# A change to a kernel

A Trainium2 kernel in Tile for eight cores. Each change is traced through the code before it is run; then its result is given, and at the end why.

## The inputs

From the reference program:

~~~python
D_MODEL = 1024
BATCH = 1
SEQ = 1024
DEPTH = 1
D_MIX = D_MODEL
SB_HEADS = 8
HEAD_DIM = 64
SB_WIDTH = SB_HEADS * HEAD_DIM
CONV_GROUPS = 8
CONV_WIDTH = D_MIX - SB_WIDTH
CONV_K = 3
SB_BLOCK = 128
N_KEYS = 128
N_EXPERTS = N_KEYS * N_KEYS
PEER_HEADS = 8
PEER_DK = 256
D_HALF = PEER_DK // 2
PEER_TOPK = 16
PEER_CHUNK = 128
EPS = 1e-6
kernel_name = "hymba_sb_conv_peer_block"
_drawn_inputs = setup_float32
def setup_float32(seed: int = 0) -> dict:
    key = jax.random.key(0)
    ks = jax.random.split(key, 14)
    f32 = jnp.float32
    nrm = lambda k, shape, s: jax.random.normal(k, shape, f32) * s
    gain = lambda k, shape: 1.0 + 0.02 * jax.random.normal(k, shape, f32)
    return {
        "x": jax.random.normal(ks[0], (BATCH, SEQ, D_MODEL), f32),
        "mix_norm_g": gain(ks[1], (DEPTH, D_MODEL)),
        "w_in": nrm(ks[2], (DEPTH, D_MODEL, 3 * SB_WIDTH + 3 * CONV_WIDTH), D_MODEL ** -0.5),
        "conv_w": nrm(ks[3], (DEPTH, CONV_K, CONV_WIDTH), 0.5),
        "conv_b": nrm(ks[4], (DEPTH, CONV_WIDTH), 0.02),
        "attn_out_g": gain(ks[5], (DEPTH, SB_WIDTH)),
        "conv_out_g": gain(ks[6], (DEPTH, CONV_WIDTH)),
        "w_out": nrm(ks[7], (DEPTH, D_MIX, D_MODEL), D_MIX ** -0.5),
        "ffn_norm_g": gain(ks[8], (DEPTH, D_MODEL)),
        "peer_wq": nrm(ks[9], (DEPTH, D_MODEL, PEER_HEADS * PEER_DK), D_MODEL ** -0.5),
        "peer_keys": nrm(ks[10], (DEPTH, 2, PEER_HEADS, N_KEYS, D_HALF), D_HALF ** -0.5),
        "peer_u": nrm(ks[11], (DEPTH, N_EXPERTS, D_MODEL), D_MODEL ** -0.5),
        "peer_v": nrm(ks[12], (DEPTH, N_EXPERTS, D_MODEL), 0.5),
        "final_norm_g": gain(ks[13], (D_MODEL,)),
    }
def setup_float32(seed=0):
    import zlib
    import numpy as np
    out = dict(_drawn_inputs(seed))
    spreads = {}
    factors = {}
    for name, (base, spread) in spreads.items():
        noise = np.random.default_rng([zlib.crc32(name.encode()), seed]).standard_normal(out[name].shape)
        drawn = base * np.exp(spread * noise) if base else spread * noise
        out[name] = __import__('jax').numpy.asarray(drawn.astype(out[name].dtype))
    for name, factor in factors.items():
        out[name] = (out[name] * factor).astype(out[name].dtype)
    return out
def setup_inputs():
    return {k: jnp.asarray(v).astype(jnp.bfloat16) for k, v in setup_float32(0).items()}
~~~

## The kernel

This version passes the check below. Lines that stand in the diff are not repeated here, as marked.

~~~python
import concourse.bass as bass
from concourse import mybir
ACT = mybir.ActivationFunctionType
OP = mybir.AluOpType
BF = mybir.dt.bfloat16
F32 = mybir.dt.float32
I32 = mybir.dt.int32
AX = mybir.AxisListType
GROUPS = [list(range(8))]
def input_shard_spec():
    return {
        "peer_u": (None, ("core_a", "core_b", "hbm"), None),
        "peer_v": (None, ("core_a", "core_b", "hbm"), None),
    }
def kernel(tc, ins, outs):
    nc = tc.nc
    x_d = ins["x"][0]
    w_in_d = ins["w_in"][0]
    w_out_d = ins["w_out"][0]
    wq_d = ins["peer_wq"][0]
    keys_d = ins["peer_keys"][0]
    u_d = ins["peer_u"][0]
    v_d = ins["peer_v"][0]
    out_d = outs[0][0]
    pid = nc.sync.partition_id()
    def exchange(out_ap, in_ap, **pat):
        with tc.collective(replica_groups=GROUPS, shared_outs=[out_ap], sems=1) as cc:
            (recv,) = cc.sems
            inc = cc.remote_dma_broadcast_einops(out_ap, in_ap, remote_sem=recv, **pat)
            cc.wait_inc(recv, inc, acquire=[out_ap])
    pers_cm = tc.sbuf_pool(name="pers", bufs=1)
    pers = pers_cm.__enter__()
    ps_cm = tc.psum_pool(name="psum", bufs=1)
# ... lines 34 to 45 stand in the diff
    nc.gpsimd.iota(di[:], [[1, 128]], base=0, channel_multiplier=-1)
    df = tmp.tile([128, 128], F32, name="df")
    nc.vector.tensor_copy(df[:], di[:])
    ident = pers.tile([128, 128], BF, name="ident")
    nc.vector.tensor_single_scalar(ident[:], df[:], 0.0, op=OP.is_equal)
    cmask = pers.tile([128, 128], BF, name="cmask")
    nc.vector.tensor_single_scalar(cmask[:], df[:], 0.0, op=OP.is_gt)
    negL = pers.tile([128, 128], BF, name="negL")
    nc.vector.tensor_scalar(negL[:], df[:], 0.0, -1.0, op0=OP.is_le, op1=OP.mult)
    bad = pers.tile([128, 128], BF, name="bad")
    nc.vector.tensor_scalar(bad[:], df[:], 0.0, -1.0e30, op0=OP.is_le, op1=OP.mult)
    negones = pers.tile([128, 128], BF, name="negones")
    nc.vector.memset(negones[:], -1.0)
    ii = pers.tile([128, 128], I32, name="ii")
    nc.gpsimd.iota(ii[:], [[1, 128]], base=0, channel_multiplier=0)
    iob = pers.tile([128, 128], BF, name="iob")
    nc.vector.tensor_copy(iob[:], ii[:])
    half2 = pers.tile([128, 2], BF, name="half2")
    nc.vector.memset(half2[:], 0.0)
    nc.vector.memset(half2[0:64, 0:1], 1.0)
    nc.vector.memset(half2[64:128, 1:2], 1.0)
    qscale = pers.tile([128, 1], F32, name="qscale")
    nc.vector.memset(qscale[0:64, :], 0.125)
    nc.vector.memset(qscale[64:128, :], 1.0)
    mhalf = pers.tile([128, 1], F32, name="mhalf")
    nc.vector.memset(mhalf[:], -0.5)
    pair = pers.tile([128, 128], F32, name="pair")
    pr2 = tmp.tile([128, 128], F32, name="pr2")
    nc.vector.tensor_single_scalar(pair[:], df[:], 0.0, op=OP.is_equal)
    for off in (64.0, -64.0):
        nc.vector.tensor_single_scalar(pr2[:], df[:], off, op=OP.is_equal)
        nc.vector.tensor_tensor(out=pair[:], in0=pair[:], in1=pr2[:], op=OP.add)
    identf = pers.tile([128, 128], F32, name="identf")
    nc.vector.tensor_single_scalar(identf[:], df[:], 0.0, op=OP.is_equal)
    iot = pers.tile([128, 128, 16], BF, name="iot")
    nc.vector.tensor_copy(iot[:], iob[:].unsqueeze(2).to_broadcast([128, 128, 16]))
    pmi = tmp.tile([128, 64], I32, name="pmi")
    nc.gpsimd.iota(pmi[:], [[0, 64]], base=0, channel_multiplier=1)
    nc.vector.tensor_single_scalar(pmi[:], pmi[:], 15, op=OP.bitwise_and)
    pmf = tmp.tile([128, 64], F32, name="pmf")
    nc.vector.tensor_copy(pmf[:], pmi[:])
    iof = tmp.tile([128, 64], F32, name="iof")
    nc.vector.tensor_copy(iof[:], ii[:, 0:64])
    nc.vector.tensor_tensor(out=pmf[:], in0=iof[:], in1=pmf[:], op=OP.subtract)
    sel = pers.tile([128, 4, 64], BF, name="sel")
    for pp in range(4):
        nc.vector.tensor_single_scalar(sel[:, pp, :], pmf[:], 16.0 * pp, op=OP.is_equal)
    tmp_cm.__exit__(None, None, None)
    ut_cm = tc.sbuf_pool(name="utp", bufs=1, side="right")
    utp = ut_cm.__enter__()
    UT = utp.tile([128, 16, 8, 128], BF, name="UT")
    xn_all = [utp.tile([128, 8, 8, 64], BF, name=f"xn_all{h}") for h in range(2)]
    xnT = [pers.tile([128, 8, 64], BF, name=f"xnT{h}") for h in range(2)]
    x1 = [pers.tile([128, 512], F32, name=f"x1_{h}") for h in range(2)]
    keysT = pers.tile([128, 16, 128], BF, name="keysT")
    fg = pers.tile([128, 512], BF, name="fg")
    gT = pers.tile([128, 28], F32, name="gT")
    def rstd(ms, scale, rows):
        t = pers.tile([128, ms.shape[1]], F32, name="rs_t", tag="rs_t", bufs=4)
        r = pers.tile([128, ms.shape[1]], F32, name="rs_r", tag="rs_r", bufs=4)
        nc.vector.tensor_scalar(t[:rows], ms, scale, 1e-6, op0=OP.mult, op1=OP.add)
        nc.gpsimd.tensor_tensor(out=r[:rows], in0=t[:rows], in1=mhalf[:rows].to_broadcast([rows, ms.shape[1]]), op=OP.pow)
# ... lines 108 to 115 stand in the diff
    fa = fa_cm.__enter__()
    selr = fa.tile([4, 4, 128], F32, name="selr")
# ... lines 118 to 124 stand in the diff
    nc.vector.memset(graw[:], 0.0)
    wS = fa.tile([128, 8, 3, 2, 64], BF, name="wS")
    w_in_v = w_in_d.rearrange("(c p) (s f) -> p c s f", p=128, s=6)
    for n in range(4):
        load_x(n)
    nc.sync.dma_start(out=graw[0:8, :], in_=ins["mix_norm_g"][0].rearrange("(r f) -> r f", r=8))
    nc.sync.dma_start(out=graw[8:16, :], in_=ins["ffn_norm_g"][0].rearrange("(r f) -> r f", r=8))
    nc.sync.dma_start(out=graw[16:24, 0:64], in_=ins["attn_out_g"][0].rearrange("(r f) -> r f", r=8))
    nc.sync.dma_start(out=graw[16:24, 64:128], in_=ins["conv_out_g"][0].rearrange("(r f) -> r f", r=8))
    nc.sync.dma_start(out=graw[24:27, 64:128], in_=ins["conv_w"][0][:, bass.ds(pid * 64, 64)])
    nc.sync.dma_start(out=graw[27:28, 64:128], in_=ins["conv_b"][:, bass.ds(pid * 64, 64)])
    for s in (0, 3, 1, 4, 2, 5):
        nc.sync.dma_start(out=wS[:, :, s % 3, s // 3, :], in_=w_in_v[:, :, s, bass.ds(pid * 64, 64)])
    for n in range(4, 8):
        load_x(n)
# ... lines 140 to 168 stand in the diff
        tp = ut_tile()
        for c in range(8):
            nc.tensor.transpose(tp[:, c, :], ust[j][:, c * 128:(c + 1) * 128], ident[:])
        if j % 2:
            nc.scalar.copy(UT[:, j], tp[:])
        else:
            nc.vector.tensor_copy(UT[:, j], tp[:])
    def keys_group(q):
        tp = ut_tile()
# ... lines 178 to 226 stand in the diff
    u = fb.tile([128, 1026], BF, name="u")
    y = fb.tile([128, 1024], F32, name="y")
# ... lines 229 to 242 stand in the diff
            zp = mm_tile()
            nc.tensor.matmul(zp[:, 0:w], lhsT=kT[0:64, j * 128:(j + 1) * 128], rhs=qT[0:64, t0:t0 + w], start=True, stop=True)
            s_ = fb.tile([128, 512], BF, name=f"sp{h}_{j}")
            nc.scalar.activation(s_[:, 0:w], zp[:, 0:w], ACT.Softplus)
# ... lines 247 to 321 stand in the diff
    V = late.tile([128, 16, 1024], BF, name="V")
# ... lines 323 to 354 stand in the diff
    B4 = [128, 8, 16, 16]
    nc.vector.tensor_tensor(out=cand[:], in0=vov[:, :, 0, :].unsqueeze(3).to_broadcast(B4), in1=vov[:, :, 1, :].unsqueeze(2).to_broadcast(B4), op=OP.add)
# ... lines 357 to 398 stand in the diff
            nc.vector.tensor_tensor(out=o1[:], in0=iot[:], in1=col(0), op=OP.is_equal)
            nc.vector.tensor_tensor(out=o1[:], in0=o1[:], in1=col(2), op=OP.mult)
            for t4 in range(4):
                wp = w_tile([128, 4, 128])
                for k in range(4):
# ... lines 404 to 424 stand in the diff
            g3 = G[:, :, pc, :].rearrange("p j (r a) -> p j r a", r=8)
            nc.vector.tensor_tensor(out=g3, in0=g3, in1=wr[q][:, :, :, o:o + 16].rearrange("p r j a -> p j r a"), op=OP.mult)
            pb = tail.tile([128, 1024], BF, name="pb", tag="pb", bufs=2)
            for dh in range(2):
                dp = mm_tile()
                for j in range(16):
                    nc.tensor.matmul(dp[:], lhsT=G[:, j, pc, :], rhs=V[:, j, dh * 512:(dh + 1) * 512], start=(j == 0), stop=(j == 15))
                if dh == 0:
                    nc.scalar.copy(pb[:, 0:512], dp[:])
                else:
                    nc.vector.tensor_copy(pb[:, 512:1024], dp[:])
            rp = tail.tile([128, 1024], BF, name="rp", tag="rp", bufs=2)
            exchange(rp[:], pb[:], rearrange="R (S a) d -> S (R a) d")
            for dh in range(2):
                nc.tensor.matmul(F[64 * dh:64 * dh + 64, :], lhsT=sel[:, pp, :], rhs=rp[:, dh * 512:(dh + 1) * 512], start=(pp == 0), stop=(pp == 3))
        nc.vector.tensor_tensor(out=x1[h][:], in0=F[:], in1=x1[h][:], op=OP.add)
# ... lines 441 to 447 stand in the diff
        nc.vector.scalar_tensor_tensor(ob[:], x1[h][:], r3[:, 0:1], fg[:], op0=OP.mult, op1=OP.mult)
        og = tail.tile([128, 8, 512], BF, name="og", tag="og", bufs=2)
        exchange(og[:], ob[:], repeat="R p d -> S p R d")
        for dh in range(2):
# ... lines 452 to 456 stand in the diff
~~~

## The check

Each version is built for the chip and then run in the instruction-level simulator with its race detector on. The run must end, and the outputs must be finite and agree with the reference within bounds. A version can fail by a data race, a semaphore race, a deadlock, NaN or inf, wrong values, a read of memory that it has not written, or a refusal by the build. The simulator fills memory that was never written with NaN and refuses most reads of bytes that still belong to an earlier tile. Tile gives a tile its slot at its first write; tiles of one tag take their slots in the order in which the code first writes them, while other ready work may be reordered; a deadlock over slots is found when the kernel is built.

## Change 1, to the kernel above

~~~diff
--- before.py
+++ after.py
@@ -34,12 +34,14 @@
     ps = ps_cm.__enter__()
     def mm_tile(shape=(128, 512), dt=F32):
         return ps.tile(list(shape), dt, name="mm", tag="mm", bufs=3)
-    def tr_tile(shape=(128, 8, 128), dt=BF):
-        return ps.tile(list(shape), dt, name="tr", tag="tr", bufs=1)
     def ut_tile(shape=(128, 8, 128), dt=BF):
         return ps.tile(list(shape), dt, name="ut", tag="ut", bufs=2)
+    def av_tile(shape=(128, 512), dt=F32):
+        return ps.tile(list(shape), dt, name="av", tag="av", bufs=1)
     def w_tile(shape=(128, 512), dt=F32):
         return ps.tile(list(shape), dt, name="wps", tag="wps", bufs=2)
+    def after(inst, target):
+        tc.add_manual_dep(inst.ins, target.ins.name, mybir.DependencyInfo(mybir.DependencyClass.Sync, mybir.DependencyReason.DATA), reason="order")
     tmp_cm = tc.sbuf_pool(name="tmp", bufs=1)
     tmp = tmp_cm.__enter__()
     di = tmp.tile([128, 128], I32, name="di")
@@ -108,8 +110,10 @@
         return r
     mid_cm = tc.sbuf_pool(name="mid", bufs=1)
     mid = mid_cm.__enter__()
-    wq = mid.tile([128, 8, 2048], BF, name="wq")
-    wout = mid.tile([128, 8, 1024], BF, name="wout")
+    wq = mid.tile([128, 8, 2048], BF, name="wq", offset=0)
+    wout = mid.tile([128, 8, 1024], BF, name="wout", offset=32768)
+    us_cm = tc.sbuf_pool(name="ustp", bufs=1, side="right")
+    us = us_cm.__enter__()
     fc_cm = tc.sbuf_pool(name="frontC", bufs=1)
     fc = fc_cm.__enter__()
     fa_cm = tc.sbuf_pool(name="frontA", bufs=1)
@@ -118,7 +122,7 @@
     nc.vector.tensor_copy(selr[:], identf[0:4, 0:4].unsqueeze(2).to_broadcast([4, 4, 128]))
     xt = []
     def load_x(n):
-        t = fa.tile([128, 1024], BF, name="xt", tag="xt", bufs=8)
+        t = mid.tile([128, 1024], BF, name=f"xt{n}", offset=2048 * n)
         nc.sync.dma_start(out=t[:], in_=x_d[n * 128:(n + 1) * 128, :])
         xt.append(t)
     graw = fc.tile([28, 128], BF, name="graw")
@@ -140,29 +144,27 @@
     u_v = u_d.rearrange("(j e) d -> j e d", e=128)
     ust = []
     def load_u(j):
-        t = fc.tile([128, 1024], BF, name="ust", tag="ust", bufs=12)
+        t = us.tile([128, 1024], BF, name="ust", tag="ust", bufs=12)
         nc.sync.dma_start(out=t[:], in_=u_v[j])
         ust.append(t)
-    for j in range(8):
-        load_u(j)
     x_own = []
     for h in range(2):
         t = fc.tile([128, 512], BF, name=f"xown{h}")
         for dh in range(2):
             nc.sync.dma_start(out=t[64 * dh:64 * dh + 64, :], in_=x_d[bass.ds(pid * 64 + 512 * h, 64), dh * 512:(dh + 1) * 512])
         x_own.append(t)
+    for j in range(6):
+        load_u(j)
     nc.sync.dma_start(out=wout[0:64], in_=w_out_d[0:512, :].rearrange("(r p) d -> p r d", p=64))
     nc.sync.dma_start(out=wout[64:128], in_=w_out_d[512:1024, :].rearrange("(r p) d -> p r d", p=64))
-    for j in range(8, 12):
+    for j in range(6, 16):
         load_u(j)
-    kraw = fc.tile([128, 16, 128], BF, name="kraw")
+    kraw = us.tile([128, 16, 128], BF, name="kraw")
     for two in range(2):
         nc.sync.dma_start(out=kraw[:, two::2, :], in_=keys_d[two].rearrange("h n d -> n h d"))
-    for j in range(12, 16):
-        load_u(j)
     wq_v = wq_d.rearrange("(c p) n -> p c n", p=128)
-    for c in range(8):
-        nc.sync.dma_start(out=wq[:, c, :], in_=wq_v[:, c, :])
+    def load_wq(c, target):
+        after(nc.sync.dma_start(out=wq[:, c, :], in_=wq_v[:, c, :]), target)
     for dh in range(2):
         nc.sync.dma_start(out=fg[64 * dh:64 * dh + 64, :], in_=ins["final_norm_g"][dh * 512:(dh + 1) * 512].unsqueeze(0).to_broadcast([64, 512]))
     def ut_group(j):
@@ -178,49 +180,66 @@
         for k in range(8):
             nc.tensor.transpose(tp[:, k, :], kraw[:, q * 8 + k, :], ident[:])
         nc.vector.tensor_copy(keysT[:, q * 8:(q + 1) * 8, :], tp[:])
-    gps = tr_tile([128, 28])
+    ms_cm = tc.manual_schedule(engines={mybir.EngineType.PE})
+    ms_cm.__enter__()
+    def warm(n):
+        wt = av_tile()
+        for k in range(n):
+            nc.tensor.matmul(wt[:], lhsT=negones[:], rhs=wsrc[:], start=True, stop=True)
+    wsrc = fa.tile([128, 512], BF, name="wsrc")
+    nc.gpsimd.memset(wsrc[:], 0.0)
+    warm(10)
+    gps = ut_tile([128, 28])
     nc.tensor.transpose(gps[:], graw[:], ident[0:28, 0:28])
     nc.vector.tensor_copy(gT[:], gps[:])
     g_mix, g_ffn, g_out = gT[:, 0:8], gT[:, 8:16], gT[:, 16:24]
-    wSg = wS
     for c in range(8):
-        nc.vector.tensor_scalar(wSg[:, c], wS[:, c], g_mix[:, c:c + 1], None, op0=OP.mult)
-    xT = fa.tile([128, 8, 1024], BF, name="xT")
+        eng = nc.vector if c % 4 != 3 else nc.gpsimd
+        eng.tensor_scalar(wS[:, c], wS[:, c], g_mix[:, c:c + 1], None, op0=OP.mult)
+    xT = mid.tile([128, 8, 1024], BF, name="xT", offset=16384)
     pj = [fc.tile([128, 1024], BF, name=f"pj{g}") for g in range(3)]
-    rb = [None, None]
-    for th in range(2):
-        ss = fa.tile([128, 4], F32, name="ss", tag="ss", bufs=2)
-        for k in range(4):
-            n = 4 * th + k
-            tp = ut_tile()
-            for c in range(8):
-                nc.tensor.transpose(tp[:, c, :], xt[n][:, c * 128:(c + 1) * 128], ident[:])
-            nc.vector.tensor_copy(xT[:, :, n * 128:(n + 1) * 128], tp[:])
-            junk = fa.tile([128, 1024], BF, name="junk", tag="junk", bufs=2)
-            nc.scalar.activation(junk[:], xt[n][:], ACT.Square, accum_out=ss[:, k:k + 1])
-        r = rstd(ss[:], 1.0 / 1024, 128)
-        rTp = tr_tile([4, 128], F32)
+    ssq = [fa.tile([128, 4], F32, name=f"ss{th}") for th in range(2)]
+    rb = [fa.tile([128, 512], F32, name=f"rb{th}") for th in range(2)]
+    def xtr(n):
+        tp = ut_tile()
+        for c in range(8):
+            nc.tensor.transpose(tp[:, c, :], xt[n][:, c * 128:(c + 1) * 128], ident[:])
+        nc.vector.tensor_copy(xT[:, :, n * 128:(n + 1) * 128], tp[:])
+        junk = fa.tile([128, 1024], BF, name="junk", tag="junk", bufs=2)
+        nc.scalar.activation(junk[:], xt[n][:], ACT.Square, accum_out=ssq[n // 4][:, n % 4:n % 4 + 1])
+    def rows(th):
+        r = rstd(ssq[th][:], 1.0 / 1024, 128)
+        rTp = ut_tile([4, 128], F32)
         nc.tensor.transpose(rTp[:], r[:], identf[:])
         rTs = fa.tile([4, 128], F32, name="rTs", tag="rTs", bufs=2)
         nc.vector.tensor_copy(rTs[:], rTp[:])
         rbp = w_tile()
         for k in range(4):
             nc.tensor.matmul(rbp[:, k * 128:(k + 1) * 128], lhsT=selr[:, k, :], rhs=rTs[:], start=True, stop=True)
-        rb = fa.tile([128, 512], F32, name="rb", tag="rb", bufs=2)
-        nc.vector.tensor_copy(rb[:], rbp[:])
+        nc.scalar.copy(rb[th][:], rbp[:])
+    def proj(th, g, mid=None):
         sl = slice(th * 512, (th + 1) * 512)
-        for g in range(3):
-            p = mm_tile()
-            for c in range(8):
-                nc.tensor.matmul(p[:], lhsT=wSg[:, c, g].rearrange("p a b -> p (a b)"), rhs=xT[:, c, sl], start=(c == 0), stop=(c == 7))
-            nc.vector.scalar_tensor_tensor(pj[g][:, sl], p[:], qscale[:, 0:1] if g == 0 else 1.0, rb[:], op0=OP.mult, op1=OP.mult)
+        p = mm_tile()
+        for c in range(8):
+            nc.tensor.matmul(p[:], lhsT=wS[:, c, g].rearrange("p a b -> p (a b)"), rhs=xT[:, c, sl], start=(c == 0), stop=(c == 7))
+        nc.vector.scalar_tensor_tensor(pj[g][:, sl], p[:], qscale[:, 0:1] if g == 0 else 1.0, rb[th][:], op0=OP.mult, op1=OP.mult)
     vt = fc.tile([128, 8, 64], BF, name="vt")
-    vps = tr_tile([128, 8, 64])
-    for n in range(8):
-        nc.tensor.transpose(vps[:, n, :], pj[2][0:64, n * 128:(n + 1) * 128], ident[0:64, 0:64])
-    nc.vector.tensor_copy(vt[:], vps[:])
-    fa_cm.__exit__(None, None, None)
-    fb_cm = tc.sbuf_pool(name="frontB", bufs=1, reuse_waits="tile")
+    def vtr(th):
+        vps = ut_tile([128, 4, 64])
+        for k in range(4):
+            n = 4 * th + k
+            nc.tensor.transpose(vps[:, k, :], pj[2][0:64, n * 128:(n + 1) * 128], ident[0:64, 0:64])
+        nc.scalar.copy(vt[:, 4 * th:4 * th + 4, :], vps[:])
+    for n in range(4):
+        xtr(n)
+    rows(0)
+    warm(8)
+    for g in range(3):
+        proj(0, g)
+        if g < 2:
+            xtr(4 + 2 * g)
+            xtr(5 + 2 * g)
+    fb_cm = tc.sbuf_pool(name="frontB", bufs=1)
     fb = fb_cm.__enter__()
     send = fb.tile([128, 1024], BF, name="send")
     hi = slice(64, 128)
@@ -229,14 +248,14 @@
     nc.vector.memset(u[hi, 0:2], 0.0)
     def conv(h):
         a, b = 512 * h, 512 * h + 512
-        nc.gpsimd.tensor_tensor(out=u[hi, a + 2:b + 2], in0=pj[1][hi, a:b], in1=pj[2][hi, a:b], op=OP.mult)
+        nc.vector.tensor_tensor(out=u[hi, a + 2:b + 2], in0=pj[1][hi, a:b], in1=pj[2][hi, a:b], op=OP.mult)
         nc.gpsimd.tensor_scalar(y[hi, a:b], u[hi, a + 2:b + 2], gT[hi, 26:27], gT[hi, 27:28], op0=OP.mult, op1=OP.add)
         nc.vector.scalar_tensor_tensor(y[hi, a:b], u[hi, a + 1:b + 1], gT[hi, 25:26], y[hi, a:b], op0=OP.mult, op1=OP.add)
         nc.vector.scalar_tensor_tensor(y[hi, a:b], u[hi, a:b], gT[hi, 24:25], y[hi, a:b], op0=OP.mult, op1=OP.add)
         nc.vector.tensor_tensor(out=send[hi, a:b], in0=y[hi, a:b], in1=pj[0][hi, a:b], op=OP.mult)
     qT, kT = pj[0], pj[1]
     sp = {}
-    for h in range(2):
+    def zs(h):
         for j in range(4 * h + 4):
             t0 = max(512 * h, 128 * j)
             w = 512 * h + 512 - t0
@@ -247,75 +266,166 @@
             if t0 == 128 * j:
                 nc.vector.tensor_tensor(out=s_[:, 0:128], in0=s_[:, 0:128], in1=cmask[:], op=OP.mult)
             sp[h, j] = (s_, t0, w)
-        conv(h)
-    a2a_in = []
-    for h in range(2):
-        op = w_tile([64, 512])
+    ats = {}
+    def logits(h, j):
         nj = 4 * h + 4
-        for j in range(nj):
-            s_, t0, w = sp[h, j]
-            lp = mm_tile()
-            diag = t0 == 128 * j
-            nc.tensor.matmul(lp[:, 0:w], lhsT=kT[0:64, j * 128:(j + 1) * 128], rhs=qT[0:64, t0:t0 + w], start=True, stop=False)
-            if diag:
-                nc.tensor.matmul(lp[:, 0:128], lhsT=ident[:], rhs=bad[:], start=False, stop=False)
-            for j2 in range(j + 1, nj):
-                s2, t2, w2 = sp[h, j2]
-                nc.tensor.matmul(lp[:, w - w2:w], lhsT=negones[:], rhs=s2[:, 0:w2], start=False, stop=False)
-            nc.tensor.matmul(lp[:, 0:w], lhsT=negL[:], rhs=s_[:, 0:w], start=False, stop=True)
-            at = fb.tile([128, 512], BF, name="at", tag="at", bufs=4)
-            nc.scalar.activation(at[:, 0:w], lp[:, 0:w], ACT.Exp)
-            nc.tensor.matmul(op[:, 512 - w:512], lhsT=vt[:, j, :], rhs=at[:, 0:w], start=(j == 0), stop=(j == nj - 1))
-        nc.vector.tensor_copy(send[0:64, h * 512:(h + 1) * 512], op[:])
+        s_, t0, w = sp[h, j]
+        lp = mm_tile()
+        nc.tensor.matmul(lp[:, 0:w], lhsT=kT[0:64, j * 128:(j + 1) * 128], rhs=qT[0:64, t0:t0 + w], start=True, stop=False)
+        if t0 == 128 * j:
+            nc.tensor.matmul(lp[:, 0:128], lhsT=ident[:], rhs=bad[:], start=False, stop=False)
+        for j2 in range(j + 1, nj):
+            s2, t2, w2 = sp[h, j2]
+            nc.tensor.matmul(lp[:, w - w2:w], lhsT=negones[:], rhs=s2[:, 0:w2], start=False, stop=False)
+        nc.tensor.matmul(lp[:, 0:w], lhsT=negL[:], rhs=s_[:, 0:w], start=False, stop=True)
+        at = fb.tile([128, 512], BF, name="at", tag="at", bufs=4)
+        nc.scalar.activation(at[:, 0:w], lp[:, 0:w], ACT.Exp)
+        ats[h, j] = at
+    avp = {}
+    def av(h, j):
+        if j == 0:
+            avp[h] = av_tile([64, 512])
+        s_, t0, w = sp[h, j]
+        nc.tensor.matmul(avp[h][:, 512 - w:512], lhsT=vt[:, j, :], rhs=ats[h, j][:, 0:w], start=(j == 0), stop=(j == 4 * h + 3))
+    rvs = []
+    def exch_o(h):
+        nc.vector.tensor_copy(send[0:64, h * 512:(h + 1) * 512], avp[h][:])
         rv = fb.tile([128, 8, 64], BF, name=f"rv{h}")
         exchange(rv[:], send[:, h * 512:(h + 1) * 512], rearrange="R p (S t) -> S p R t")
-        if h == 0:
-            for r in range(8):
-                nc.vector.tensor_scalar(wout[:, r, :], wout[:, r, :], g_out[:, r:r + 1], None, op0=OP.mult)
+        rvs.append(rv)
+    sqi = []
+    def oproj(h):
+        rv = rvs[h]
         sq = fb.tile([128, 8, 64], BF, name="sq", tag="sq", bufs=2)
-        nc.vector.tensor_tensor(out=sq[:], in0=rv[:], in1=rv[:], op=OP.mult)
-        sps = w_tile([128, 2])
-        for dh in range(2):
-            for r in range(8):
-                nc.tensor.matmul(sps[64 * dh:64 * dh + 64], lhsT=sq[:, r, :], rhs=half2[:], start=(r == 0), stop=(r == 7))
+        sqi.append(nc.vector.tensor_tensor(out=sq[:], in0=rv[:], in1=rv[:], op=OP.mult))
+        sps = ut_tile([128, 2], F32)
+        wps = [w_tile() for _ in range(2)]
+        for r in range(8):
+            for part in range(2):
+                rows_ = slice(64 * part, 64 * part + 64)
+                for dh in range(2):
+                    nc.tensor.matmul(wps[part][64 * dh:64 * dh + 64, :], lhsT=rv[rows_, r, :], rhs=wout[rows_, r, dh * 512:(dh + 1) * 512], start=(r == 0), stop=(r == 7))
+            if r == 1:
+                for dh in range(2):
+                    for r2_ in range(8):
+                        nc.tensor.matmul(sps[64 * dh:64 * dh + 64], lhsT=sq[:, r2_, :], rhs=half2[:], start=(r2_ == 0), stop=(r2_ == 7))
         rr = rstd(sps[:], 1.0 / 512, 128)
         acc = x1[h]
-        wps = [mm_tile() for _ in range(2)]
-        for r in range(8):
-            for part in range(2):
-                rows = slice(64 * part, 64 * part + 64)
-                for dh in range(2):
-                    nc.tensor.matmul(wps[part][64 * dh:64 * dh + 64, :], lhsT=rv[rows, r, :], rhs=wout[rows, r, dh * 512:(dh + 1) * 512], start=(r == 0), stop=(r == 7))
         nc.vector.scalar_tensor_tensor(acc[:], wps[0][:], rr[:, 0:1], x_own[h][:], op0=OP.mult, op1=OP.add)
         nc.vector.scalar_tensor_tensor(acc[:], wps[1][:], rr[:, 1:2], acc[:], op0=OP.mult, op1=OP.add)
+    xnf = [fb.tile([128, 512], F32, name=f"xnf{h}") for h in range(2)]
+    def fnorm(h):
+        acc = x1[h]
         junk2 = fb.tile([128, 512], BF, name="junk2", tag="junk2", bufs=2)
         ss2 = fb.tile([128, 1], F32, name="ss2", tag="ss2", bufs=2)
         nc.scalar.activation(junk2[:], acc[:], ACT.Square, accum_out=ss2[:])
-        sp2 = w_tile([128, 1])
+        sp2 = ut_tile([128, 1], F32)
         nc.tensor.matmul(sp2[:], lhsT=pair[:], rhs=ss2[:], start=True, stop=True)
         r2 = rstd(sp2[:], 1.0 / 1024, 128)
-        xnf = fb.tile([128, 512], F32, name="xnf", tag="xnf", bufs=2)
-        nc.vector.tensor_scalar(xnf[:], acc[:], r2[:, 0:1], None, op0=OP.mult)
-        tp = tr_tile([128, 4, 128], F32)
+        nc.vector.tensor_scalar(xnf[h][:], acc[:], r2[:, 0:1], None, op0=OP.mult)
+    def xntr(h):
+        tp = ut_tile([128, 4, 128], F32)
         for k in range(4):
-            nc.tensor.transpose(tp[:, k, :], xnf[:, k * 128:(k + 1) * 128], identf[:])
+            nc.tensor.transpose(tp[:, k, :], xnf[h][:, k * 128:(k + 1) * 128], identf[:])
         nc.vector.tensor_tensor(out=xnT[h][:].rearrange("p (dh k) t -> p k dh t", dh=2), in0=tp[:].rearrange("p k (dh t) -> p k dh t", dh=2), in1=g_ffn.rearrange("p (dh k) -> p k dh", dh=2).unsqueeze(3).to_broadcast([128, 4, 2, 64]), op=OP.mult)
         exchange(xn_all[h][:], xnT[h][:], repeat="R p c i -> S p R c i")
+    zs(0)
+    proj(1, 0)
+    conv(0)
+    rows(1)
+    proj(1, 1)
+    vtr(0)
+    logits(0, 0)
+    logits(0, 1)
+    proj(1, 2)
+    av(0, 0)
+    logits(0, 2)
+    av(0, 1)
+    logits(0, 3)
+    av(0, 2)
+    ut_group(0)
+    av(0, 3)
+    exch_o(0)
+    for r in range(8):
+        nc.gpsimd.tensor_scalar(wout[:, r, :], wout[:, r, :], g_out[:, r:r + 1], None, op0=OP.mult) if r % 2 else nc.vector.tensor_scalar(wout[:, r, :], wout[:, r, :], g_out[:, r:r + 1], None, op0=OP.mult)
+    zs(1)
+    conv(1)
+    vtr(1)
+    for j in range(1, 4):
+        ut_group(j)
+    logits(1, 0)
+    logits(1, 1)
+    av(1, 0)
+    oproj(0)
+    for c in range(4):
+        load_wq(c, sqi[0])
+    for j in range(2, 5):
+        logits(1, j)
+        av(1, j - 1)
+    fnorm(0)
+    for j in range(5, 8):
+        logits(1, j)
+        av(1, j - 1)
+        if j == 6:
+            xntr(0)
+    ut_group(4)
+    av(1, 7)
+    exch_o(1)
+    for j in range(5, 12):
+        ut_group(j)
+    oproj(1)
+    ut_group(12)
+    ut_group(13)
+    fnorm(1)
+    ut_group(14)
+    ut_group(15)
+    xntr(1)
+    keys_group(0)
+    keys_group(1)
     fb_cm.__exit__(None, None, None)
-    for j in range(16):
-        ut_group(j)
-    for q in range(2):
-        keys_group(q)
+    fa_cm.__exit__(None, None, None)
     fc_cm.__exit__(None, None, None)
-    qTt = pers.tile([128, 16, 128], BF, name="qTt")
-    for g in range(4):
-        p = mm_tile([128, 4, 128])
+    us_cm.__exit__(None, None, None)
+    gp_cm = tc.sbuf_pool(name="gp", bufs=1, side="right", reuse_waits="tile")
+    gp = gp_cm.__enter__()
+    G = gp.tile([128, 16, 8, 128], BF, name="G")
+    def up(h, j):
+        p = mm_tile()
+        first = None
+        for c in range(8):
+            i = nc.tensor.matmul(p[:], lhsT=UT[:, j, c, :], rhs=xn_all[h][:, :, c, :], start=(c == 0), stop=(c == 7))
+            first = first or i
+        nc.scalar.activation(G[:, j, 4 * h:4 * h + 4, :].rearrange("p q (r a) -> p r q a", r=8), p[:].rearrange("p (r q a) -> p r q a", r=8, q=4), ACT.Gelu_apprx_tanh)
+        return first
+    first_up = up(0, 0)
+    for c in range(4, 8):
+        load_wq(c, first_up)
+    for j in range(1, 6):
+        up(0, j)
+    qTt = gp.tile([128, 16, 128], BF, name="qTt")
+    sc = gp.tile([128, 16, 128], F32, name="sc")
+    sci = sc[:].bitcast(I32)
+    def qproj(g):
+        p = w_tile([128, 4, 128])
         for k in range(4):
             hc = g * 4 + k
             for h in range(2):
                 for c in range(8):
                     nc.tensor.matmul(p[:, k, h * 64:(h + 1) * 64], lhsT=wq[:, c, hc * 128:(hc + 1) * 128], rhs=xnT[h][:, c, :], start=(c == 0), stop=(c == 7))
-        nc.scalar.copy(qTt[:, g * 4:(g + 1) * 4, :], p[:])
+        nc.vector.tensor_copy(qTt[:, g * 4:(g + 1) * 4, :], p[:])
+    def scores(g):
+        p = ut_tile([128, 4, 128], F32)
+        for k in range(4):
+            hc = g * 4 + k
+            nc.tensor.matmul(p[:, k, :], lhsT=qTt[:, hc, :], rhs=keysT[:, hc, :], start=True, stop=True)
+        nc.vector.scalar_tensor_tensor(sci[:, g * 4:(g + 1) * 4, :], p[:].bitcast(I32), -128, ii[:].unsqueeze(1).to_broadcast([128, 4, 128]), op0=OP.bitwise_and, op1=OP.bitwise_or)
+    qproj(0)
+    for g in range(1, 4):
+        qproj(g)
+        scores(g - 1)
+    up(0, 6)
+    scores(3)
+    ms_cm.__exit__(None, None, None)
     mid_cm.__exit__(None, None, None)
     late_cm = tc.sbuf_pool(name="late", bufs=1, reuse_waits="tile")
     late = late_cm.__enter__()
@@ -323,32 +433,27 @@
     v_v = v_d.rearrange("(j e) d -> e j d", e=128)
     for j in range(0, 16, 4):
         nc.sync.dma_start(out=V[:, j:j + 4, :], in_=v_v[:, j:j + 4, :])
-    ws = [late.tile([128, 128, 32], BF, name="ws", tag="ws", bufs=2) for _ in range(4)]
-    sc = late.tile([128, 16, 128], F32, name="sc")
-    sci = sc[:].bitcast(I32)
-    vals = late.tile([128, 16, 16], F32, name="vals")
-    for g in range(4):
-        p = mm_tile([128, 4, 128])
-        for k in range(4):
-            hc = g * 4 + k
-            nc.tensor.matmul(p[:, k, :], lhsT=qTt[:, hc, :], rhs=keysT[:, hc, :], start=True, stop=True)
-        nc.vector.scalar_tensor_tensor(sci[:, g * 4:(g + 1) * 4, :], p[:].bitcast(I32), -128, ii[:].unsqueeze(1).to_broadcast([128, 4, 128]), op0=OP.bitwise_and, op1=OP.bitwise_or)
+    wrt = [late.tile([128, 8, 16, 32], BF, name="wr", tag="wr", bufs=2) for _ in range(4)]
+    rt_cm = tc.sbuf_pool(name="routing", bufs=1, reuse_waits="tile")
+    rtp_ = rt_cm.__enter__()
+    ws = [rtp_.tile([128, 128, 32], BF, name="ws", tag="ws", bufs=2) for _ in range(4)]
+    vals = rtp_.tile([128, 16, 16], F32, name="vals")
     for hc in range(16):
         nc.vector.max(out=vals[:, hc, 0:8], in_=sc[:, hc, :])
         nc.vector.match_replace(out=sc[:, hc, :], in_to_replace=vals[:, hc, 0:8], in_values=sc[:, hc, :], imm_value=-3.0e38)
         nc.vector.max(out=vals[:, hc, 8:16], in_=sc[:, hc, :])
     vv = vals[:].rearrange("p (h two) k -> p h two k", two=2)
-    vi = late.tile([128, 16, 16], I32, name="vi")
+    vi = rtp_.tile([128, 16, 16], I32, name="vi")
     nc.vector.tensor_single_scalar(vi[:], vals[:].bitcast(I32), 127, op=OP.bitwise_and)
     viv = vi[:].rearrange("p (h two) k -> p h two k", two=2)
-    i1s = late.tile([128, 8, 16], I32, name="i1s")
+    i1s = rtp_.tile([128, 8, 16], I32, name="i1s")
     nc.vector.tensor_single_scalar(i1s[:], viv[:, :, 0, :], 7, op=OP.logical_shift_left)
-    cand = late.tile([128, 8, 16, 16], F32, name="cand")
+    cand = rtp_.tile([128, 8, 16, 16], F32, name="cand")
     ci2 = sc[:].rearrange("p x n -> p (x n)").bitcast(I32)
     ci4 = ci2.rearrange("p (h a b) -> p h a b", h=8, a=16)
-    off = late.tile([128, 16], F32, name="off")
+    off = rtp_.tile([128, 16], F32, name="off")
     nc.vector.tensor_copy(off[:], vals[:, :, 3])
-    vo = late.tile([128, 16, 16], F32, name="vo")
+    vo = rtp_.tile([128, 16, 16], F32, name="vo")
     nc.vector.tensor_tensor(out=vo[:], in0=vals[:], in1=off[:].unsqueeze(2).to_broadcast([128, 16, 16]), op=OP.subtract)
     vov = vo[:].rearrange("p (h two) k -> p h two k", two=2)
     nc.vector.tensor_single_scalar(vov[:, :, 0, :], vov[:, :, 0, :], 1.0 / 64, op=OP.add)
@@ -357,42 +462,42 @@
     nc.vector.tensor_tensor(out=ci4, in0=i1s[:].unsqueeze(3).to_broadcast(B4), in1=viv[:, :, 1, :].unsqueeze(2).to_broadcast(B4), op=OP.bitwise_or)
     cf = cand[:].rearrange("p h a b -> p (h a b)").bitcast(I32)
     nc.vector.scalar_tensor_tensor(cf, cf, -16384, ci2, op0=OP.bitwise_and, op1=OP.bitwise_or)
-    best = late.tile([128, 8, 16], F32, name="best")
+    best = rtp_.tile([128, 8, 16], F32, name="best")
     for hh in range(8):
         cv = cand[:, hh].rearrange("p a b -> p (a b)")
         nc.vector.max(out=best[:, hh, 0:8], in_=cv)
         nc.vector.match_replace(out=cv, in_to_replace=best[:, hh, 0:8], in_values=cv, imm_value=-3.0e38)
         nc.vector.max(out=best[:, hh, 8:16], in_=cv)
     bi = best[:].bitcast(I32)
-    r1i = late.tile([128, 128], I32, name="r1i")
-    r2i = late.tile([128, 128], I32, name="r2i")
+    r1i = rtp_.tile([128, 128], I32, name="r1i")
+    r2i = rtp_.tile([128, 128], I32, name="r2i")
     bif = bi.rearrange("p h k -> p (h k)")
     nc.vector.tensor_scalar(r1i[:], bif, 7, 127, op0=OP.logical_shift_right, op1=OP.bitwise_and)
     nc.vector.tensor_single_scalar(r2i[:], bif, 127, op=OP.bitwise_and)
-    rt = late.tile([128, 3, 128], BF, name="rt")
+    rt = rtp_.tile([128, 3, 128], BF, name="rt")
     nc.vector.tensor_copy(rt[:, 0, :], r1i[:])
     nc.vector.tensor_copy(rt[:, 1, :], r2i[:])
-    ex = late.tile([128, 8, 16], F32, name="ex")
+    ex = rtp_.tile([128, 8, 16], F32, name="ex")
     nc.vector.tensor_tensor(out=ex[:], in0=best[:], in1=best[:, :, 0:1].to_broadcast([128, 8, 16]), op=OP.subtract)
-    th_ = late.tile([128, 8, 16], F32, name="th_")
+    th_ = rtp_.tile([128, 8, 16], F32, name="th_")
     nc.scalar.activation(th_[:], ex[:], ACT.Tanh, scale=0.5)
     nc.vector.tensor_scalar(ex[:], th_[:], -1.0, 1.0, op0=OP.mult, op1=OP.add)
     nc.vector.reciprocal(ex[:], ex[:])
     nc.vector.scalar_tensor_tensor(ex[:], th_[:], 1.0, ex[:], op0=OP.add, op1=OP.mult)
-    sm = late.tile([128, 8], F32, name="sm")
+    sm = rtp_.tile([128, 8], F32, name="sm")
     nc.vector.tensor_reduce(out=sm[:], in_=ex[:], axis=AX.X, op=OP.add)
     nc.vector.reciprocal(sm[:], sm[:])
     nc.vector.tensor_tensor(out=rt[:, 2, :].rearrange("p (h k) -> p h k", h=8), in0=ex[:], in1=sm[:].unsqueeze(2).to_broadcast([128, 8, 16]), op=OP.mult)
     rtp = ut_tile([128, 3, 128])
     for k in range(3):
         nc.tensor.transpose(rtp[:, k, :], rt[:, k, :], ident[:])
-    rT = late.tile([128, 3, 128], BF, name="rT")
+    rT = rtp_.tile([128, 3, 128], BF, name="rT")
     nc.vector.tensor_copy(rT[:], rtp[:])
     wr = []
     for q in range(4):
         for t16 in range(2):
-            o2 = late.tile([128, 128, 16], BF, name="o2", tag="o2", bufs=2)
-            o1 = late.tile([128, 128, 16], BF, name="o1", tag="o1", bufs=2)
+            o2 = rtp_.tile([128, 128, 16], BF, name="o2", tag="o2", bufs=2)
+            o1 = rtp_.tile([128, 128, 16], BF, name="o1", tag="o1", bufs=2)
             tsl = slice(q * 32 + t16 * 16, q * 32 + t16 * 16 + 16)
             col = lambda k: rT[:, k, tsl].unsqueeze(1).to_broadcast([128, 128, 16])
             nc.vector.tensor_tensor(out=o2[:], in0=iot[:], in1=col(1), op=OP.is_equal)
@@ -404,21 +509,18 @@
                     nc.tensor.matmul(wp[:, k, :], lhsT=o2[:, :, t4 * 4 + k], rhs=o1[:, :, t4 * 4 + k], start=True, stop=True)
                 tb = t16 * 16 + t4 * 4
                 nc.scalar.copy(ws[q][:, :, tb:tb + 4].rearrange("p i t -> p t i"), wp[:])
-        wrq = late.tile([128, 8, 16, 32], BF, name="wr", tag="wr", bufs=2)
+        wrq = wrt[q]
         exchange(wrq[:].rearrange("p r j t -> p r (j t)"), ws[q][:].rearrange("p (s j) t -> p s (j t)", s=8), rearrange="R p S x -> S p R x")
         wr.append(wrq)
-    G = late.tile([128, 16, 8, 128], BF, name="G")
+    rt_cm.__exit__(None, None, None)
     for h in range(2):
         for j in range(16):
-            p = mm_tile()
-            for c in range(8):
-                nc.tensor.matmul(p[:], lhsT=UT[:, j, c, :], rhs=xn_all[h][:, :, c, :], start=(c == 0), stop=(c == 7))
-            nc.scalar.activation(G[:, j, 4 * h:4 * h + 4, :].rearrange("p q (r a) -> p r q a", r=8), p[:].rearrange("p (r q a) -> p r q a", r=8, q=4), ACT.Gelu_apprx_tanh)
-    ut_cm.__exit__(None, None, None)
-    tail_cm = tc.sbuf_pool(name="tail", bufs=1, side="right", reuse_waits="tile")
+            if h or j > 6:
+                up(h, j)
+    tail_cm = tc.sbuf_pool(name="tail", bufs=1, reuse_waits="tile")
     tail = tail_cm.__enter__()
     for h in range(2):
-        F = w_tile()
+        F = av_tile()
         for pp in range(4):
             pc = h * 4 + pp
             q, o = pc // 2, (pc % 2) * 16
@@ -441,7 +543,7 @@
         junk3 = tail.tile([128, 512], BF, name="junk3", tag="junk3", bufs=2)
         ss3 = tail.tile([128, 1], F32, name="ss3", tag="ss3", bufs=2)
         nc.scalar.activation(junk3[:], x1[h][:], ACT.Square, accum_out=ss3[:])
-        sp3 = tr_tile([128, 1], F32)
+        sp3 = ut_tile([128, 1], F32)
         nc.tensor.matmul(sp3[:], lhsT=pair[:], rhs=ss3[:], start=True, stop=True)
         r3 = rstd(sp3[:], 1.0 / 1024, 128)
         ob = tail.tile([128, 512], BF, name="ob", tag="ob", bufs=2)
@@ -452,5 +554,7 @@
             nc.sync.dma_start(out=out_d[h * 512:(h + 1) * 512, dh * 512:(dh + 1) * 512].rearrange("(r i) d -> i r d", r=8), in_=og[64 * dh:64 * dh + 64])
     tail_cm.__exit__(None, None, None)
     late_cm.__exit__(None, None, None)
+    gp_cm.__exit__(None, None, None)
+    ut_cm.__exit__(None, None, None)
     ps_cm.__exit__(None, None, None)
     pers_cm.__exit__(None, None, None)
~~~

### Trace

1. The diff in order.
   - PSUM: tag `tr` goes and `av` comes with one buffer.
   - `after` adds a manual edge.
   - `wq`, `wout`, `xt{n}` and `xT` get offsets in `mid`. `ust` and `kraw` move to `us` on the right side.
   - The loads are reordered; `load_wq` carries an edge to a target instruction.
   - `manual_schedule` on PE, with `warm`, `xtr`, `rows`, `proj` and `vtr`.
   - `fb` now opens inside `fa`. `conv` uses the Vector engine for its first product.
   - The attention is split into `zs`, `logits`, `av`, `exch_o`, `oproj`, `fnorm` and `xntr`, called in a flat list.
   - `gp` holds `G`, `qTt` and `sc`. `up`, `qproj` and `scores` run under the manual order.
   - `late` is split into `late` and `routing`. `tail` is on the left, `F` uses `av`, `sp3` uses `ut`, and the closing exits change.

2. PSUM banks. `mm` 3, `ut` 2, `av` 1 and `wps` 2 make 8 banks of 2 KiB. `ut` is at most [128, 8, 128] BF or [128, 4, 128] F32, which is 2048 bytes, and `wps` [128, 4, 128] F32 is also 2048. The eight banks suffice.

3. SBUF, both close phases, in bytes.
   - `pers`: 1280 (five masks), 512, 256, 96, 512, 512, 4096, 512, 2048, 4096, 4096, 1024, 128 and 256 give about 19424.
   - Front phase: `mid` 49152, `fc` 9472, `fa` 18496 (`selr` 2048, `wS` 6144, `wsrc` 1024, `rb` 4096, `junk` 4096, the rest about 1088) and `fb` about 34912. The left side is 131456. The right side is `UT` 32768, `xn_all` 16384, `ust` 24576 and `kraw` 4096, or 77824. The total is 209280.
   - Routing phase: left 19424 + `V` 32768 + `wr` 16384 + `routing` 48736 = 117312. The right side is 49152 + 45056 = 94208. The total is 211520.
   - The Trainium skill's SBUF page leaves about 208 KiB. Both fit, the second by about 1,300 bytes.

4. Pool nesting. The left side closes `fb`, `fa`, `fc`, then `mid`, and later `routing`, `tail`, `late`. The right side closes `us` before `gp` opens, then `gp`, then `ut`. Both sides are last in, first out.

5. Does `wq` (0 to 32768) destroy `xt` (0 to 16384) or `xT` (16384 to 32768)? The first `load_wq` comes after `oproj(0)` in the code. The last reads are `xtr(7)` for `xt` and `proj(1, 2)` for `xT`, both earlier in the code, so `wq` follows their releases. `after(..., sqi[0])` needs only `rv0`, which needs no `wq`. `first_up` needs `UT[:, 0]` and `xn_all[0]`, again no `wq`. Neither edge closes a cycle.

6. `warm` writes an `av` tile with 10 and then 8 matmuls, each `start=True`, and nothing reads it. `wsrc` is memset on gpsimd before `warm(10)`; `negones` is memset earlier. `avp[0]`, then `avp[1]`, follow in the one slot. `exch_o(0)` copies `avp[0]` out before `av(1, 0)` writes, so the slot frees in time.

7. First half in code order. `xtr(0..3)` fill `ssq[0]` columns 0 to 3 and `xT` columns 0 to 511. `rows(0)` ends with `nc.scalar.copy(rb[th][:], rbp[:])`, writing `rb[0]`. Then `proj(0, g)` reads `rb[0]` for g = 0, 1, 2. For g = 0 the loop adds `xtr(4)` and `xtr(5)`, for g = 1 `xtr(6)` and `xtr(7)`, and g = 2 adds none. `ssq[1]` and `xT` columns 512 to 1023 are then complete. Each read follows its write.

8. Second half, who writes `rb[1]` before its first read? The flat list reads `zs(0)`, `proj(1, 0)`, `conv(0)`, `rows(1)`, `proj(1, 1)`. `proj(1, 0)` issues `nc.vector.scalar_tensor_tensor(pj[g][:, sl], p[:], qscale[:, 0:1] if g == 0 else 1.0, rb[th][:], ...)` with th = 1. The only writer of `rb[1]` is the copy inside `rows(1)`, two calls later. `rb` is created by `rb = [fa.tile([128, 512], F32, name=f"rb{th}") for th in range(2)]` and has no memset. `zs(0)` and `conv(0)` do not touch it in their printed lines. Could an earlier call fill it? `rows(0)` writes index 0 only.

9. Can the scheduler repair that order? Dependencies come from the order in which instructions are traced. At the read no write of `rb[1]` has been recorded, so there is no read-after-write edge. The later copy is instead a write after that read and must follow it. On every legal schedule the multiply therefore takes `rb[1]` before it is filled. The tile has no first write by then, so it has no slot either. If it were given bytes, they would be unwritten or another tile's.

10. Consequence. `pj[0]` columns 512 to 1023 would be a product with those bytes: the queries of the second half, and `conv(1)`'s gate. `proj(1, 1)` and `proj(1, 2)` come after `rows(1)` and read `rb[1]` properly. The fault is exactly one read, on every core.

11. The remaining attention order. `zs(0)` uses only columns 0 to 511 of `pj[0]` and `pj[1]`, written by `proj(0, 0)` and `proj(0, 1)`. `vtr(0)` fills `vt[:, 0:4]` before `av(0, 0)`, and `vtr(1)` fills `vt[:, 4:8]` before `av(1, 4)`. `zs(1)` follows `proj(1, 1)`. `conv(1)` follows `proj(1, 2)`. `at` has 4 slots, and at most two or so live logits wait for their `av`. These orders hold.

12. `oproj(h)`: `wps[0]` takes row tile 0 to 63 and `wps[1]` takes 64 to 127, each its own bank. The PSUM page warns that different row tiles must not access one bank at the same time; separate tiles avoid it. Within a bank `dh` picks different quadrants, so the two `start=(r == 0)` clear separate zero regions. `sps` sits in a third bank. `wout` scaling precedes `oproj(0)` in the code, and its operands are SBUF, legal for gpsimd.

13. `ust` has 12 slots, and loads 12 to 15 await `ut_group(0..3)`, which need nothing loaded after them. `keys_group` reads `kraw` after its DMAs. `up(0, 0..6)` run early, and the later loop's `if h or j > 6` covers 7 to 15 and all of h = 1, so `G` is whole.

14. Weighing. Space, banks, nesting, slots and row tiles close. One fault remains: `proj(1, 0)` reads `rb[1]` ahead of `rows(1)`, certain on every schedule. The forecast is a read of memory that was never written, met at that multiply. Less likely, the builder trips over the tile without a slot and reports the fault under another heading.

Verdict before the run: it reads memory that it has not written, or goes out of bounds (chance of passing: 4 in 100).

### Result

The version read memory that it had not written, or went out of bounds.

~~~text
concourse.bass_interp.WorkerFailure: Worker process crashed during simulation: 1 (exit code 1), 2 (exit code 1), 3 (exit code 1), 4 (exit code 1), 5 (exit code 1), 6 (exit code 1), 7 (exit code 1), 8 (exit code 1)
Worker 1 raised RuntimeError: Attempt to read data for sbuf tensor rb1_295 (id: 76) accessed memory that's uninitialized
(The other workers' errors are in this exception's `raised`, and on stderr.)
~~~

## Trying a fix

Step 8 found this fault: the message's uninitialized `rb1_295` is `rb[1]`, read by `proj(1, 0)` ahead of `rows(1)`. All eight workers failed. A repair must trace `rows(1)` before that first read; a memset would only replace the missing scale with wrong values.

~~~diff
--- before.py
+++ after.py
@@ -331,7 +331,7 @@
         exchange(xn_all[h][:], xnT[h][:], repeat="R p c i -> S p R c i")
     zs(0)
+    rows(1)
     proj(1, 0)
     conv(0)
-    rows(1)
     proj(1, 1)
     vtr(0)
~~~

`xtr(4)` to `xtr(7)` already fill `ssq[1]`, so `rows(1)` can run directly after `zs(0)` and fill `rb[1]` before all three second-half projections. No tile or byte is added; the order of `ut`, `wps` and `mm` tiles stays free of a cycle, since `rows(1)` needs nothing from `proj(1, 0)`. The failed run reached simulation, so the build accepted the pools. A hidden fault in the new overlaps of `routing` and `tail`, or in the later exchanges, remains the main risk. Chance of passing: 80 in 100.

The patched version passed the check.

The run confirms that calling `rows(1)` before `proj(1, 0)` is enough for the check; the patched version was not run on a chip. The patch cures the fault, since the multiply now waits for the copy that fills `rb[1]`. It gives up the place that the manual TensorE order gave the matmuls of `proj(1, 0)`, ahead of the transpose in `rows(1)`. The rest of the change stays, and no other place needed mending.

## Why change 1 failed

Tile draws dependencies in the order in which instructions are traced, as step 9 says. A read traced before any write of its tile gets no read-after-write edge, and the manual order on PE cannot supply one afterwards.

Before the change, each pass of the loop over `th` ran `nc.vector.tensor_copy(rb[:], rbp[:])` ahead of its own projections, so the copy was always traced first.

A chip would be harmed too (not run): by the code's order the multiply takes whatever bytes lie there, and columns 512 to 1023 of `pj[0]`, the second half's queries and convolution gate, come out wrong.

The trace in hindsight. Step 8 decided it: the only writer of `rb[1]` sits in `rows(1)`, "two calls later" than the read; recounted, that is right. Step 9's "so it has no slot either" hindered nothing: the build finished and the simulator read the tile as a placed one, though when it got its slot is not shown. Its alternative of bytes "unwritten or another tile's" is settled as unwritten. The space sums of step 3 recount to 209280 and 211520, with about 1,300 bytes to spare. The patched version leaves tiles and offsets alone and passes, so the doubts over space, banks, slots and `wq` edges in steps 2 to 6 and 11 to 13 are settled for the check. Every line of `zs` and `conv` is printed, in the listing or in the diff, and none touches `rb`.

To carry over. When a loop body is split into helpers called from a flat list, check for each tile shared between helpers that the calls writing what a read needs stand before the call that reads it, index by index.
